# A change to a kernel

A Trainium2 kernel in Tile for eight cores. Each change is traced through the code before it is run; then its result is given, and at the end why.

## The inputs

From the reference program:

~~~python
D_MODEL = 1024
BATCH = 1
SEQ = 256
DEPTH = 2
N_MIXERS = 2
N_POOL_LAYERS = (DEPTH + 1) // 2
N_MOBA_LAYERS = DEPTH // 2
POOL_WINDOWS = (2, 4, 8, 16)
N_POOL_GROUPS = len(POOL_WINDOWS)
POOL_GROUP_DIM = D_MODEL // N_POOL_GROUPS
N_HEADS = 16
HEAD_DIM = D_MODEL // N_HEADS
MOBA_BLOCK = 256
MOBA_TOPK = 3
Q_CHUNK = 32
N_EXPERT_GROUPS = 4
EXPERTS_PER_GROUP = 8
N_EXPERTS = N_EXPERT_GROUPS * EXPERTS_PER_GROUP
EXPERT_TOPK = 2
D_EXPERT = D_MODEL // 4
RMS_EPS = 1e-6
kernel_name = "hybrid_pool_moba_hmoe_adaln"
_drawn_inputs = setup_float32
def setup_float32(seed: int = 0) -> dict:
    key = jax.random.key(0)
    ks = jax.random.split(key, 20)
    D, F, E, G = D_MODEL, D_EXPERT, N_EXPERTS, N_EXPERT_GROUPS
    nrm = lambda k, shape, s: jax.random.normal(k, shape, jnp.float32) * s
    return {
        "x": nrm(ks[0], (BATCH, SEQ, D), 1.0),
        "c": nrm(ks[1], (BATCH, D), 1.0),
        "ada_w": nrm(ks[2], (DEPTH, D, 6 * D), D ** -0.5),
        "ada_b": nrm(ks[3], (DEPTH, 6 * D), 0.02),
        "norm_mix_g": 1.0 + nrm(ks[4], (DEPTH, D), 0.05),
        "norm_ffn_g": 1.0 + nrm(ks[5], (DEPTH, D), 0.05),
        "pool_w": nrm(ks[6], (N_POOL_LAYERS, N_POOL_GROUPS, POOL_GROUP_DIM, POOL_GROUP_DIM), POOL_GROUP_DIM ** -0.5),
        "pool_scale": 1.0 + nrm(ks[7], (N_POOL_LAYERS, D), 0.1),
        "w_qkv": nrm(ks[8], (N_MOBA_LAYERS, D, 3 * D), D ** -0.5),
        "w_o": nrm(ks[9], (N_MOBA_LAYERS, D, D), D ** -0.5),
        "router_group_w": nrm(ks[10], (DEPTH, D, G), D ** -0.5),
        "router_expert_w": nrm(ks[11], (DEPTH, D, E), D ** -0.5),
        "exp_w_gate": nrm(ks[12], (DEPTH, E, D, F), D ** -0.5),
        "exp_w_up": nrm(ks[13], (DEPTH, E, D, F), D ** -0.5),
        "exp_w_down": nrm(ks[14], (DEPTH, E, F, D), F ** -0.5),
        "final_norm_g": 1.0 + nrm(ks[15], (D,), 0.05),
    }
def setup_float32(seed=0):
    import zlib
    import numpy as np
    out = dict(_drawn_inputs(seed))
    spreads = {}
    factors = {}
    for name, (base, spread) in spreads.items():
        noise = np.random.default_rng([zlib.crc32(name.encode()), seed]).standard_normal(out[name].shape)
        drawn = base * np.exp(spread * noise) if base else spread * noise
        out[name] = __import__('jax').numpy.asarray(drawn.astype(out[name].dtype))
    for name, factor in factors.items():
        out[name] = (out[name] * factor).astype(out[name].dtype)
    return out
def setup_inputs():
    return {k: jnp.asarray(v).astype(jnp.bfloat16) for k, v in setup_float32(0).items()}
~~~

## The kernel

This version passes the check below.

~~~python
import contextlib
import numpy as np
import ml_dtypes
import concourse.bass as bass
from concourse import mybir
ACT = mybir.ActivationFunctionType
ALU = mybir.AluOpType
AX = mybir.AxisListType
BF = mybir.dt.bfloat16
F32 = mybir.dt.float32
F16 = mybir.dt.float16
R8 = ("core_a", "core_b", "hbm")
T, D, NT, DT = 256, 1024, 32, 8
WINDOWS = (2, 4, 8, 16)
EPS = 1e-6
def input_shard_spec():
    return {
        "ada_w": (None, None, R8),
        "ada_b": (None, R8),
        "w_o": (None, R8, None),
        "exp_w_gate": (None, R8, None, None),
        "exp_w_up": (None, R8, None, None),
        "exp_w_down": (None, R8, None, None),
    }
def _tables():
    tb = np.zeros((8, 64, 4, NT), np.float32)
    tq = np.zeros((8, 64, NT), np.float16)
    ts = np.zeros((8, 128, 512), np.float32)
    t = np.arange(T)
    for r in range(8):
        tok = np.concatenate([16 * r + np.arange(16), 128 + 16 * r + np.arange(16)])
        win = np.concatenate([16 * r + np.arange(-16, 16), 112 + 16 * r + np.arange(32)])
        same = (win[:, None] == tok[None]).astype(np.float32)
        tq[r] = same
        for g, w in enumerate(WINDOWS):
            cnt = np.minimum(tok + 1, w).astype(np.float32)
            block = np.arange(64)[:, None] // 32 == np.arange(NT)[None] // 16
            band = ((win[:, None] <= tok[None]) & (win[:, None] > tok[None] - w) & (win[:, None] >= 0) & block).astype(np.float32)
            tb[r, :, g] = band / cnt[None] - same
        for e in range(4):
            ts[r, 4 * r + e, 128 * e:128 * (e + 1)] = 1.0
    bf = ml_dtypes.bfloat16
    tk = np.zeros((8, 3, 512), bf)
    for r in range(8):
        for h in range(2):
            v = (t * 2.0 ** (-8.0 * (2 * r + h + 1) / 16)).astype(np.float32)
            for i in range(3):
                tk[r, i, 256 * h:256 * h + 256] = v.astype(bf)
                v = v - v.astype(bf).astype(np.float32)
    q = np.arange(128)
    causal = np.where(q[:, None] >= q[None], 0.0, -1e30).astype(bf)
    core = np.concatenate([tb.reshape(512, -1).view(np.uint16), tq.reshape(512, -1).view(np.uint16)], 1)
    ids = np.concatenate([np.eye(128).astype(bf).view(np.uint16), np.eye(128).astype(np.float16).view(np.uint16), causal.view(np.uint16)], 1)
    return core.view(bf), ts.astype(bf).reshape(1024, -1), tk.reshape(24, 512), ids.view(bf)
def kernel(tc, ins, outs):
    nc = tc.nc
    out = outs[0]
    ncore, nsel, nkey, nid = _tables()
    core_d = nc.inline_tensor(ncore, "tab_core")
    sel_d = nc.inline_tensor(nsel, "tab_sel")
    key_d = nc.inline_tensor(nkey, "tab_key")
    id_d = nc.inline_tensor(nid, "tab_id")
    V, S, P, PE = nc.vector, nc.scalar, nc.gpsimd, nc.tensor
    SY = nc.sync
    H = 16
    with tc.sbuf_pool(name="sb", bufs=1) as sb, tc.psum_pool(name="ps", bufs=1) as psp:
        def bank(dtype=F32):
            return psp.tile([128, 512 if dtype == F32 else 1024], dtype, name="bank", tag="bank", bufs=4)
        def acc_banks(h):
            return [psp.tile([128, 4, 128], F32, name=f"acc{h}{b}", tag=f"acc{h}{b}") for b in range(2)]
        def after(load_, ins_):
            tc.add_manual_dep(load_.ins, ins_.ins.name,
                              mybir.DependencyInfo(mybir.DependencyClass.Sync, mybir.DependencyReason.DATA), reason="pace")
        chain = []
        def load(o, i, gate=None, depth=2, q=SY):
            l = q.dma_start(out=o, in_=i)
            if gate is not None:
                after(l, gate)
            if len(chain) >= depth:
                after(l, chain[-depth])
            chain.append(l)
            return l
        order = tc.manual_schedule(engines={mybir.EngineType.PE, mybir.EngineType.SP})
        order.__enter__()
        warm = S.preload_act_table_set("natural_log_exp_and_others")
        pid = nc.sync.partition_id()
        cv = sb.tile([8, 128], BF, name="cv")
        P.dma_start(out=cv[:], in_=ins["c"][0].rearrange("(k p) -> k p", p=128))
        ada = [sb.tile([128, DT, 768], BF, name=f"ada{l}", tag="ada") for l in range(2)]
        def load_ada(l, hs, q, depth=2):
            for h in hs:
                load(ada[l][:, 2 * h:2 * h + 2, :], ins["ada_w"][l, 256 * h:256 * h + 256, :].rearrange("(k p) f -> p k f", p=128), q=q, depth=depth)
        idt = sb.tile([128, 384], BF, name="idt")
        identb = idt[:, 0:128]
        ident = idt[:, 128:256].bitcast(F16)
        causal = idt[:, 256:384]
        S.dma_start(out=idt[:], in_=id_d[:, :])
        load_ada(0, (0, 1), S, 9)
        x_sb = sb.tile([64, D], BF, name="x_sb")
        for row, n, first in ((0, 16, ((pid + 15) % 16) * 16), (16, 16, pid * 16), (32, 32, pid * 16 + 112)):
            SY.dma_start(out=x_sb[row:row + n, :], in_=ins["x"][0, bass.ds(first, n), :])
        load_ada(0, (2,), SY, 9)
        core = sb.tile([64, 288], BF, name="core")
        SY.dma_start(out=core[:], in_=core_d[bass.ds(pid * 64, 64), :])
        tband = core[:, 0:256].bitcast(F32)
        tsame = core[:, 256:288].bitcast(F16)
        load_ada(0, (3,), SY, 9)
        adab = sb.tile([1, 2, 768], BF, name="adab")
        P.dma_start(out=adab[:], in_=ins["ada_b"][:, :].rearrange("(o l) f -> o l f", o=1))
        vec = sb.tile([48, 128], BF, name="vec")
        VEC = {"nm0": 0, "nm1": 8, "nf0": 16, "nf1": 24, "psc": 32, "fin": 40}
        for row, n, ap in ((0, 16, ins["norm_mix_g"][:, :].rearrange("l (k p) -> (l k) p", p=128)),
                           (16, 16, ins["norm_ffn_g"][:, :].rearrange("l (k p) -> (l k) p", p=128)),
                           (32, 8, ins["pool_scale"][0].rearrange("(k p) -> k p", p=128)),
                           (40, 8, ins["final_norm_g"][:].rearrange("(k p) -> k p", p=128))):
            P.dma_start(out=vec[row:row + n, :], in_=ap)
        pw = sb.tile([128, 4, 2, 256], BF, name="pw", tag="pw")
        load(pw[:], ins["pool_w"][0].rearrange("g (k p) f -> p g k f", p=128))
        wrn = sb.tile([16, 128 * 36], BF, name="wrn")
        SY.dma_start(out=wrn[:, 0:512].rearrange("k (p f) -> k p f", f=4), in_=ins["router_group_w"][:, :, :].rearrange("l (k p) f -> (l k) p f", p=128))
        SY.dma_start(out=wrn[:, 512:4608].rearrange("k (p f) -> k p f", f=32), in_=ins["router_expert_w"][:, :, :].rearrange("l (k p) f -> (l k) p f", p=128))
        wg, wu, wd = ([[None] * 4 for _ in range(2)] for _ in range(3))
        share = {"wg13": "wg00", "wu13": "wu00", "wd12": "pw"}
        def load_w(l, e, what, gate=None):
            nm = f"w{what}{l}{e}"
            src = {"g": "exp_w_gate", "u": "exp_w_up", "d": "exp_w_down"}[what]
            t = sb.tile([128, 2, D] if what == "d" else [128, DT, 256], BF, name=nm, tag=share.get(nm, nm))
            n = (1 if what == "d" else 4)
            for k in range(2):
                load(t[:, n * k:n * k + n, :], ins[src][l, e, 128 * n * k:128 * n * (k + 1)].rearrange("(k p) f -> p k f", p=128), gate=gate, depth=3)
            {"g": wg, "u": wu, "d": wd}[what][l][e] = t
        ones = sb.tile([128, 128], BF, name="ones")
        V.memset(ones[:], 1.0)
        onehalf = sb.tile([1, 2], F16, name="onehalf")
        V.memset(onehalf[:, 0:1], 1.0)
        V.memset(onehalf[:, 1:2], 0.0)
        epsb = sb.tile([128, 1], F32, name="epsb")
        V.memset(epsb[:], EPS)
        oneb = sb.tile([128, 1], F32, name="oneb")
        V.memset(oneb[:], 1.0)
        first_act = []
        def act(**kw):
            a = S.activation(**kw)
            if not first_act:
                tc.add_manual_dep(a.ins, warm.ins.name, mybir.DependencyInfo(mybir.DependencyClass.NoSync, mybir.DependencyReason.DATA), reason="table")
                first_act.append(a)
            return a
        def rsqrt(o, i):
            act(out=o, in_=i, func=ACT.Ln, scale=1.0 / D, bias=epsb[:])
            act(out=o, in_=o, func=ACT.Exp, scale=-0.5)
        mods_r = [sb.tile([128, 48], F32, name=f"mods_r{l}") for l in range(2)]
        hT_r = [[sb.tile([128, 8, DT, H], F16, name=f"hT_r{i}{h}") for h in range(2)] for i in range(3)]
        yr = [[[sb.tile([128, 8, 4, H], F16, name=f"yr{i}{h}{b}") for b in range(2)] for h in range(2)] for i in range(3)]
        ct_r = [[sb.tile([32, 8, H], F16, name=f"ct_r{l}{h}") for h in range(2)] for l in range(2)]
        o_r = [sb.tile([64, 8, 256], BF, name=f"o_r{h}") for h in range(2)]
        shared = [t[:] for t in mods_r + sum(hT_r, []) + sum(sum(yr, []), []) + sum(ct_r, []) + o_r]
        with tc.collective(replica_groups=[list(range(8))], shared_outs=shared, sems=20) as cc:
            sems = list(cc.sems)
            def send(pairs, pat, how="repeat"):
                s = sems.pop(0)
                n = sum(cc.remote_dma_broadcast_einops(d, x_, remote_sem=s, **{how: pat}) for d, x_ in pairs)
                trig = cc.last_trigger
                return trig, lambda: cc.wait_inc(s, n, acquire=[d for d, _ in pairs])
            pv = bank(BF)
            PE.transpose(pv[:, 0:8], cv[:], identb[0:8, 0:8])
            cT = sb.tile([128, 8], F32, name="cT")
            V.tensor_copy(out=cT[:], in_=pv[:, 0:8])
            cn = sb.tile([128, 8], F32, name="cn")
            V.tensor_scalar(out=cn[:], in0=cT[:], scalar1=-1.0, scalar2=80.0, op0=ALU.mult, op1=ALU.min)
            mhi = sb.tile([64, 4, 64], F16, name="mhi")
            V.tensor_copy(out=mhi[:, :, 32:64], in_=tsame.unsqueeze(1).to_broadcast([64, 4, 32]))
            ss = sb.tile([64, 2], F32, name="ss")
            junk = sb.tile([64, 512], BF, name="junk")
            junk2 = sb.tile([64, 512], BF, name="junk2")
            V.scalar_tensor_tensor(out=junk2[:], in0=x_sb[:, 0:512], scalar=1.0, in1=x_sb[:, 0:512], op0=ALU.mult, op1=ALU.mult,
                                   accum_out=ss[:, 0:1])
            act(out=cn[:], in_=cn[:], func=ACT.Exp)
            act(out=junk[:], in_=x_sb[:, 512:1024], func=ACT.Square, accum_out=ss[:, 1:2])
            rs = sb.tile([64, 1], F32, name="rs")
            V.tensor_tensor(out=rs[:], in0=ss[:, 0:1], in1=ss[:, 1:2], op=ALU.add)
            act(out=rs[:], in_=rs[:], func=ACT.Ln, scale=1.0 / D, bias=epsb[0:64])
            act(out=rs[:], in_=rs[:], func=ACT.Exp, scale=-0.5)
            V.tensor_scalar(out=cn[:], in0=cn[:], scalar1=1.0, scalar2=None, op0=ALU.add)
            V.reciprocal(out=cn[:], in_=cn[:])
            ca = sb.tile([128, 8], F32, name="ca")
            V.tensor_tensor(out=ca[:], in0=cT[:], in1=cn[:], op=ALU.mult)
            c2 = sb.tile([128, 8, 2], F16, name="c2")
            V.tensor_copy(out=c2[:, :, 0], in_=ca[:])
            V.tensor_tensor(out=c2[:, :, 1], in0=ca[:], in1=c2[:, :, 0], op=ALU.subtract)
            mlo = sb.tile([64, 4, 32], F16, name="mlo")
            mf = sb.tile([64, 4, 32], F32, name="mf")
            pp = bank()
            ppv = pp[:].rearrange("p (c n) -> p c n", c=8)
            V.tensor_scalar(out=mf[:].rearrange("p g c -> p (g c)"), in0=tband, scalar1=rs[:], scalar2=None, op0=ALU.mult)
            V.tensor_copy(out=mhi[:, :, 0:32], in_=mf[:])
            V.tensor_tensor(out=mlo[:], in0=mf[:], in1=mhi[:, :, 0:32], op=ALU.subtract)
            pms = {}
            def mods_mm(l, ks):
                if l not in pms:
                    pms[l] = bank()
                pm = pms[l]
                for k in ks:
                    for j in range(6):
                        PE.matmul(pm[:, 2 * j:2 * j + 2], lhsT=ada[l][:, k, j * 128:(j + 1) * 128], rhs=c2[:, k, :],
                                  start=(k == 0 and j == 0), stop=False, skip_group_check=True)
            def mods_send(l):
                pm = pms[l]
                for j in range(6):
                    PE.matmul(pm[:, 2 * j:2 * j + 2], lhsT=adab[0:1, l, j * 128:(j + 1) * 128], rhs=onehalf[:], start=False, stop=True, skip_group_check=True)
                my = sb.tile([128, 6], F32, name=f"mymod{l}")
                made = V.tensor_reduce(out=my[:], in_=pm[:, 0:12].rearrange("p (j t) -> p j t", t=2), axis=AX.X, op=ALU.add)
                trig, wait = send([(mods_r[l][:].rearrange("p (r j) -> p r j", r=8), my[:])], "R p j -> S p R j")
                wait()
                return made
            def mcol(l, m):
                return mods_r[l][:, m * 8:(m + 1) * 8]
            def b_dt(v, n=H):
                return v.unsqueeze(2).to_broadcast([128, DT, n])
            def b_tok(v, n=H):
                return v.unsqueeze(1).to_broadcast([128, DT, n])
            def warm(n):
                dummy = psp.tile([128, 4, 128], F32, name="dummy", tag="acc11")
                for _ in range(n):
                    PE.matmul(dummy[:, 0:2, :].rearrange("p a b -> p (a b)"), lhsT=ones[:], rhs=idt[:, 0:256], start=True, stop=True)
            mods_mm(0, range(4))
            for ct in range(8):
                xs = x_sb[:, ct * 128:(ct + 1) * 128]
                PE.matmul(ppv[:, ct, :], lhsT=xs, rhs=mhi[:, ct // 2, :], start=(ct == 0), stop=False, skip_group_check=True)
                PE.matmul(ppv[:, ct, 0:32], lhsT=xs, rhs=mlo[:, ct // 2, :], start=False, stop=True, skip_group_check=True)
            xT = sb.tile([128, DT, NT], F32, name="xT")
            S.copy(out=xT[:], in_=ppv[:, :, 32:64])
            mods_mm(0, range(4, DT))
            trig0 = mods_send(0)
            for what, e in (("g", 0), ("u", 0), ("g", 1), ("u", 1)):
                load_w(0, e, what, trig0 if e == 0 else None)
            sel = sb.tile([32, 512], BF, name="sel")
            SY.dma_start(out=sel[:], in_=sel_d[bass.ds(pid * 128, 32), :])
            kpos = sb.tile([3, 512], BF, name="kpos")
            SY.dma_start(out=kpos[:], in_=key_d[bass.ds(pid * 3, 3), :])
            for what, e in (("d", 0), ("g", 2), ("u", 2), ("d", 1), ("g", 3), ("u", 3), ("d", 2), ("d", 3)):
                load_w(0, e, what)
            load_ada(1, range(4), SY)
            wqkv = sb.tile([128, DT, 3, 128], BF, name="wqkv")
            for m in range(3):
                load(wqkv[:, :, m, :], ins["w_qkv"][0][:, bass.ds(pid * 128 + m * 1024, 128)].rearrange("(k p) f -> p k f", p=128))
            wo = sb.tile([128, D], BF, name="wo")
            load(wo[:], ins["w_o"][0])
            for what, e in (("g", 0), ("u", 0), ("g", 1), ("u", 1), ("d", 0), ("d", 1), ("g", 2), ("u", 2), ("g", 3), ("u", 3), ("d", 2), ("d", 3)):
                load_w(1, e, what)
            wr = sb.tile([128, 36, 2, DT], BF, name="wr")
            prw = bank(BF)
            def wr_t(fs):
                for f in fs:
                    src = wrn[:, 0:512].rearrange("k (p f) -> k p f", f=4)[:, :, f] if f < 4 else wrn[:, 512:4608].rearrange("k (p f) -> k p f", f=32)[:, :, f - 4]
                    PE.transpose(prw[:, 16 * f:16 * f + 16], src, identb[0:16, 0:16])
            pv = bank(BF)
            PE.transpose(pv[:, 0:48], vec[:], identb[0:48, 0:48])
            vT = sb.tile([128, 48], F32, name="vT")
            V.tensor_copy(out=vT[:], in_=pv[:, 0:48])
            def vcol(nm):
                return vT[:, VEC[nm]:VEC[nm] + 8]
            def affine(l, which):
                m_sh, m_sc, nm = (0, 1, f"nm{l}") if which == "m" else (3, 4, f"nf{l}")
                a = sb.tile([128, 8], F32, name=f"A{l}{which}")
                V.scalar_tensor_tensor(out=a[:], in0=mcol(l, m_sc), scalar=1.0, in1=vcol(nm), op0=ALU.add, op1=ALU.mult)
                return a[:], mcol(l, m_sh)
            wr_t(range(20))
            early = tc.manual_schedule(engines={mybir.EngineType.DVE, mybir.EngineType.Activation})
            early.__enter__()
            a0, _ = affine(0, "m")
            pb = sb.tile([128, DT, NT], F16, name="pb")
            V.tensor_tensor(out=pb[:], in0=ppv[:, :, 0:32], in1=b_dt(a0, NT), op=ALU.mult)
            gp = sb.tile([128, 8], F32, name="gp")
            V.tensor_tensor(out=gp[:], in0=mcol(0, 2), in1=vcol("psc"), op=ALU.mult)
            af0 = affine(0, "f")
            py = bank()
            pyv = py[:, 0:256].rearrange("p (c n) -> p c n", c=8)
            for ct in range(8):
                g, m = ct // 2, ct % 2
                for k in range(2):
                    PE.matmul(pyv[:, ct, :], lhsT=pw[:, g, k, m * 128:(m + 1) * 128], rhs=pb[:, 2 * g + k, :], start=(k == 0), stop=(k == 1))
            warm(3)
            def residual(x, y, gain, nm):
                t = sb.tile([128, DT, H], F32, name=f"t_{nm}", tag="t_n", bufs=2)
                V.tensor_tensor(out=t[:], in0=y, in1=b_dt(gain), op=ALU.mult)
                xn = sb.tile([128, DT, H], F32, name=f"x_{nm}")
                V.tensor_tensor(out=xn[:], in0=x, in1=t[:], op=ALU.add)
                return xn[:]
            def stat1(x, a, nm):
                sq = sb.tile([128, DT, H], BF, name=f"sq_{nm}", tag="sq_n", bufs=2)
                act(out=sq[:], in_=x, func=ACT.Square)
                xa = sb.tile([128, DT, H], F32, name=f"xa_{nm}", tag="xa_n", bufs=2)
                V.tensor_tensor(out=xa[:], in0=x, in1=b_dt(a), op=ALU.mult)
                return sq, xa
            def stat2(sq, nm):
                p = bank()
                for k in range(DT):
                    PE.matmul(p[:, 0:H], lhsT=ones[:], rhs=sq[:, k, :], start=(k == 0), stop=(k == DT - 1))
                r = sb.tile([128, H], F32, name=f"r_{nm}")
                rsqrt(r[:], p[:, 0:H])
                return r
            def norm_send(i, h, st, b, nm):
                sq, xa = st
                return norm_apply(i, h, stat2(sq, nm), xa, b, nm)
            def norm_apply(i, h, r, xa, b, nm):
                hh = sb.tile([128, DT, H], F32, name=f"h_{nm}", tag="h_n", bufs=2)
                V.tensor_tensor(out=hh[:], in0=xa[:], in1=b_tok(r[:]), op=ALU.mult)
                hb = sb.tile([128, DT, H], F16, name=f"hb_{nm}")
                V.tensor_tensor(out=hb[:], in0=hh[:], in1=b_dt(b), op=ALU.add)
                trig, wait = send([(hT_r[i][h][:].rearrange("p r m c -> p r (m c)"), hb[:].rearrange("p m c -> p (m c)"))], "R p f -> S p R f")
                def low():
                    h2 = sb.tile([128, DT, H], F32, name=f"h2_{nm}", tag="h2_n", bufs=2)
                    V.tensor_tensor(out=h2[:], in0=hh[:], in1=b_dt(b), op=ALU.add)
                    lo = sb.tile([128, DT, H], F16, name=f"lo_{nm}")
                    V.tensor_tensor(out=lo[:], in0=h2[:], in1=hb[:], op=ALU.subtract)
                    return lo
                return wait, hb, low
            def router_a(l, h, hb, lo):
                nn = f"{l}{h}"
                pr = bank()
                for n, (src, k) in enumerate([(s_, k) for s_ in (hb, lo) for k in range(DT)]):
                    PE.matmul(pr[0:H, 0:36], lhsT=src[:, k, :], rhs=wr[:, :, l, k], start=(n == 0), stop=(n == 15))
                return pr
            def router_c(l, h, pr):
                nn = f"{l}{h}"
                lg = sb.tile([H, 36], F32, name=f"lg{nn}")
                V.tensor_copy(out=lg[:], in_=pr[0:H, 0:36])
                ngm = sb.tile([H, 1], F32, name=f"ngm{nn}")
                V.tensor_reduce(out=ngm[:], in_=lg[:, 0:4], axis=AX.X, op=ALU.max, negate=True)
                ge = sb.tile([H, 4], F32, name=f"ge{nn}")
                gs = sb.tile([H, 1], F32, name=f"gs{nn}")
                act(out=ge[:], in_=lg[:, 0:4], func=ACT.Exp, bias=ngm[:], accum_out=gs[:])
                off = sb.tile([H, 4], F32, name=f"off{nn}")
                V.tensor_scalar(out=off[:], in0=lg[:, 0:4], scalar1=ngm[:], scalar2=0.0, op0=ALU.add, op1=ALU.is_lt)
                em = sb.tile([H, 4, 8], F32, name=f"em{nn}")
                V.scalar_tensor_tensor(out=em[:], in0=off[:].unsqueeze(2).to_broadcast([H, 4, 8]), scalar=-1e30,
                                       in1=lg[:, 4:36].rearrange("p (g e) -> p g e", g=4), op0=ALU.mult, op1=ALU.add)
                emf = em[:].rearrange("p g e -> p (g e)")
                top = sb.tile([H, 8], F32, name=f"top{nn}")
                V.max(out=top[:], in_=emf)
                nv1 = sb.tile([H, 1], F32, name=f"nv1{nn}")
                V.tensor_scalar(out=nv1[:], in0=top[:, 0:1], scalar1=-1.0, scalar2=None, op0=ALU.mult)
                ex = sb.tile([H, 32], F32, name=f"ex{nn}")
                act(out=ex[:], in_=emf, func=ACT.Exp, bias=nv1[:])
                exm = sb.tile([H, 32], F32, name=f"exm{nn}")
                es = sb.tile([H, 1], F32, name=f"es{nn}")
                V.scalar_tensor_tensor(out=exm[:], in0=emf, scalar=top[:, 1:2], in1=ex[:], op0=ALU.is_ge, op1=ALU.mult, accum_out=es[:])
                den = sb.tile([H, 1], F32, name=f"den{nn}")
                V.tensor_tensor(out=den[:], in0=es[:], in1=gs[:], op=ALU.mult)
                V.reciprocal(out=den[:], in_=den[:])
                cw = sb.tile([H, 32], F16, name=f"cw{nn}")
                V.tensor_scalar(out=cw[:], in0=exm[:], scalar1=den[:], scalar2=None, op0=ALU.mult)
                return cw
            def router_b(l, h, cw):
                pt = bank(F16)
                PE.transpose(pt[0:32, 0:H], cw[:], ident[0:H, 0:H])
                ctw = sb.tile([32, H], F16, name=f"ctw{l}{h}")
                made = V.tensor_copy(out=ctw[:], in_=pt[0:32, 0:H])
                trig, wait = send([(ct_r[l][h][:], ctw[:])], "R p f -> S p R f")
                wait()
                return made
            cbs = {}
            def spread_w(l, h):
                cb = sb.tile([128, 4, 128], F16, name=f"cb{l}{h}", tag=f"cb{h}")
                p = bank()
                for e in range(4):
                    PE.matmul(p[:, e * 128:(e + 1) * 128], lhsT=sel[:, 128 * e:128 * (e + 1)], rhs=ct_r[l][h][:].rearrange("p r c -> p (r c)"),
                              start=(e == 0), stop=True, skip_group_check=True)
                V.tensor_copy(out=cb[:].rearrange("p e t -> p (e t)"), in_=p[:])
                cbs[l, h] = cb
            def moe(l, hT):
                acc, pb_, he, s2s, seen = {}, {}, {}, {}, set()
                def g(e, h, ms=(0, 1)):
                    p = pb_[e, h, ms[0]] = bank()
                    for m in ms:
                        for (w_, o) in ((wg, 0), (wu, 2)):
                            for k in range(DT):
                                PE.matmul(p[:, (o + m) * 128:(o + m + 1) * 128], lhsT=w_[l][e][:, k, m * 128:(m + 1) * 128], rhs=hT[h][:, :, k, :],
                                          start=(m == ms[0] and o == 0 and k == 0), stop=(k == 7), skip_group_check=True)
                def s(e, h, ms=(0, 1)):
                    p = pb_.pop((e, h, ms[0]))
                    n = len(ms) * 128
                    gg, uu = p[:, 128 * ms[0]:128 * ms[0] + n], p[:, 256 + 128 * ms[0]:256 + 128 * ms[0] + n]
                    t = sb.tile([128, n], F32, name="moe_t", tag="moe_t", bufs=2)
                    act(out=t[:], in_=gg, func=ACT.Exp, scale=-1.0)
                    act(out=t[:], in_=t[:], func=ACT.Ln, bias=oneb[:])
                    act(out=t[:], in_=t[:], func=ACT.Exp, scale=-1.0)
                    s1 = sb.tile([128, n], F32, name="moe_s1", tag="moe_s1", bufs=2)
                    V.tensor_tensor(out=s1[:], in0=t[:], in1=gg, op=ALU.mult)
                    s2 = sb.tile([128, len(ms), 128], F16, name="moe_s2", tag="moe_s2", bufs=5)
                    V.tensor_tensor(out=s2[:].rearrange("p m t -> p (m t)"), in0=s1[:], in1=uu, op=ALU.mult)
                    s2s[e, h, ms[0]] = s2
                def w(e, h, ms=(0, 1)):
                    s2 = s2s.pop((e, h, ms[0]))
                    o = sb.tile([128, len(ms), 128], F16, name="moe_he", tag=f"moe_he{len(ms)}", bufs=3)
                    V.tensor_tensor(out=o[:], in0=s2[:], in1=cbs[l, h][:, e:e + 1, :].to_broadcast([128, len(ms), 128]), op=ALU.mult)
                    for i, m in enumerate(ms):
                        he[e, h, m] = o[:, i, :]
                def d(e, h, ks=(0, 1)):
                    if h not in acc:
                        acc[h] = acc_banks(h)
                    for k, m in [(k, m) for k in ks for m in range(DT)]:
                        PE.matmul(acc[h][m // 4][:, m % 4, :], lhsT=wd[l][e][:, k, m * 128:(m + 1) * 128], rhs=he[e, h, k],
                                  start=((h, m // 4) not in seen), stop=(e == 3 and k == 1), skip_group_check=True)
                        seen.add((h, m // 4))
                return acc, {"g": g, "s": s, "w": w, "d": d}
            def play(prog, fs):
                for it in prog:
                    if isinstance(it, list):
                        with tc.manual_schedule(engines={mybir.EngineType.DVE}):
                            play(it, fs)
                        continue
                    if callable(it):
                        it()
                        continue
                    for tok in it.split():
                        e, h = int(tok[1]), int(tok[2])
                        ms = (("ab".index(tok[3]),),) if tok[3:] else ()
                        for f in {"G": "gs"}.get(tok[0], tok[0]):
                            fs[f](e, h, *ms)
            def evac_send(acc, i, h):
                pairs = []
                for b in range(2):
                    ys = sb.tile([128, 8, 4, H], F16, name=f"ys{i}{h}{b}", tag=f"ys{h}{b}")
                    src = acc[b][:].rearrange("p m (s c) -> p s m c", s=8)
                    made = (V.tensor_copy if b == 0 else S.copy)(out=ys[:], in_=src)
                    pairs.append((yr[i][h][b][:].rearrange("p r m c -> p r (m c)"), ys[:].rearrange("p s m c -> p s (m c)")))
                return *send(pairs, "R p S f -> S p R f", how="rearrange"), made
            def collect(i, h):
                p = bank()
                for b in range(2):
                    for r in range(8):
                        PE.matmul(p[:, b * 64:(b + 1) * 64], lhsT=ident, rhs=yr[i][h][b][:, r].rearrange("p m c -> p (m c)"),
                                  start=(b == 0 and r == 0), stop=(r == 7), skip_group_check=True)
                return p[:, 0:128].rearrange("p (m c) -> p m c", m=8)
            X1, X2, X3, X4, st, ns, cw, wt, af, lo = ({} for _ in range(10))
            af["f0"] = af0
            def norm(i, h, nm, aff, low=False):
                ns[i, h] = norm_send(i, h, st[h], aff[1], f"{nm}{h}")
            def lowp(i, h):
                lo[i, h] = ns[i, h][2]()
            def rA(l, h):
                i = 2 * l
                cw[l, h] = router_a(l, h, ns[i, h][1], lo[i, h])
            def rC(l, h):
                cw[l, h] = router_c(l, h, cw[l, h])
            def rB(l, h):
                router_b(l, h, cw[l, h])
            def F(f, *a):
                return lambda: f(*a)
            def res(X, src, y, gain, aff, nm, h):
                X[h] = residual(src, y, gain, f"{nm}{h}")
                st[h] = stat1(X[h], aff, f"s{nm}{h}")
            def half(t, h):
                return t[:, :, H * h:H * h + H]
            res(X1, half(xT, 0), half(pyv, 0), gp[:], af0[0], "1", 0)
            X1[1] = residual(half(xT, 1), half(pyv, 1), gp[:], "11")
            norm(0, 0, "f0", af0)
            wr_t(range(20, 36))
            V.tensor_copy(out=wr[:].rearrange("p f l k -> p (f l k)"), in_=prw[:, 0:576])
            st[1] = stat1(X1[1], af0[0], "s11")
            lowp(0, 0)
            norm(0, 1, "f0", af0)
            lowp(0, 1)
            rA(0, 0)
            early.__exit__(None, None, None)
            rC(0, 0)
            for h in range(2):
                ns[0, h][0]()
            acc, fs = moe(0, hT_r[0])
            def modulate1():
                mods_mm(1, (6, 7))
                mods_send(1)
            def out0(h):
                wt["y", 0, h] = evac_send(acc[h], 0, h)
            def in0(h):
                wt["y", 0, h][1]()
                X2[h] = residual(X1[h], collect(0, h), mcol(0, 5), f"2{h}")
                sq = sb.tile([128, DT, H], BF, name=f"sq_m1{h}", tag="sq_n", bufs=2)
                act(out=sq[:], in_=X2[h], func=ACT.Square)
                st[h] = sq
            def pre1a(h):
                st[h] = stat2(st[h], f"m1{h}")
            def pre1b(h):
                if h == 0:
                    af["m"], af["f"] = affine(1, "m"), affine(1, "f")
                xa = sb.tile([128, DT, H], F32, name=f"xa_m1{h}", tag="xa_n", bufs=2)
                V.tensor_tensor(out=xa[:], in0=X2[h], in1=b_dt(af["m"][0]), op=ALU.mult)
                ns[1, h] = norm_apply(1, h, st[h], xa, af["m"][1], f"m1{h}")
                ns[1, h][0]()
            qT, kT, vv = [], [], []
            def qkv(h):
                p = bank()
                for m in range(3):
                    for k in range(DT):
                        PE.matmul(p[:, m * 128:(m + 1) * 128], lhsT=wqkv[:, k, m, :], rhs=hT_r[1][h][:, :, k, :],
                                  start=(m == 0 and k == 0), stop=(k == DT - 1), skip_group_check=True)
                t = [sb.tile([128, 128], F16, name=f"qkv{h}{m}") for m in range(3)]
                S.mul(out=t[0][:], in_=p[:, 0:128], mul=0.125)
                V.tensor_copy(out=t[1][:], in_=p[:, 128:256])
                S.copy(out=t[2][:], in_=p[:, 256:384])
                qT.append(t[0]); kT.append(t[1]); vv.append(t[2])
            pns = {}
            def scores(h):
                n = 128 * (h + 1)
                ps_ = [a[:].rearrange("p m t -> p (m t)") for a in acc_banks(h)]
                for hh in range(2):
                    c = slice(64 * hh, 64 * hh + 64)
                    for j in range(h + 1):
                        o = ps_[hh][:, 128 * j:128 * (j + 1)]
                        PE.matmul(o, lhsT=qT[h][c, :], rhs=kT[j][c, :], start=(j == 0), stop=False, skip_group_check=True)
                for hh in range(2):
                    PE.matmul(ps_[hh][:, 0:n], lhsT=ones[0:3, :], rhs=kpos[:, 256 * hh:256 * hh + n], start=False, stop=False, skip_group_check=True)
                    PE.matmul(ps_[hh][:, n - 128:n], lhsT=identb, rhs=causal, start=False, stop=True, skip_group_check=True)
                pv_ = bank(F16)
                PE.transpose(pv_[:, 0:128], vv[h][:], ident)
                nm = sb.tile([128, 2], F32, name=f"nm{h}")
                for hh in range(2):
                    V.tensor_reduce(out=nm[:, hh:hh + 1], in_=ps_[hh][:, 0:n], axis=AX.X, op=ALU.max, negate=True)
                pns[h] = ps_, nm, pv_
            def exps(h):
                n = 128 * (h + 1)
                ps_, nm, pv_ = pns[h]
                sm = sb.tile([128, 2], F32, name=f"sm{h}")
                pe = sb.tile([128, 2, n], F16, name=f"pe{h}")
                for hh in range(2):
                    act(out=pe[:, hh, :], in_=ps_[hh][:, 0:n], func=ACT.Exp, bias=nm[:, hh:hh + 1], accum_out=sm[:, hh:hh + 1])
                v = sb.tile([128, 128], F16, name=f"v{h}")
                V.tensor_copy(out=v[:], in_=pv_[:, 0:128])
                vv[h] = v
                pns[h] = pe, sm
            def soft(h):
                n = 128 * (h + 1)
                pe, sm = pns[h]
                rc = sb.tile([128, 2], F32, name=f"rc{h}")
                V.reciprocal(out=rc[:], in_=sm[:])
                pn = sb.tile([128, 2, n], F16, name=f"pn{h}")
                for hh in range(2):
                    V.tensor_scalar(out=pn[:, hh, :], in0=pe[:, hh, :], scalar1=rc[:, hh:hh + 1], scalar2=None, op0=ALU.mult)
                pns[h] = pn
            def attend_t(h):
                pn, n = pns[h], 128 * (h + 1)
                ptp = bank(F16)
                for hh in range(2):
                    for j in range(h + 1):
                        PE.transpose(ptp[:, hh * n + 128 * j:hh * n + 128 * (j + 1)], pn[:, hh, 128 * j:128 * (j + 1)], ident)
                pt = sb.tile([128, 2 * n], F16, name=f"pt{h}")
                V.tensor_copy(out=pt[:], in_=ptp[:, 0:2 * n])
                pns[h] = pt
            def attend_v(h):
                pt, n = pns[h], 128 * (h + 1)
                po = bank()
                for hh in range(2):
                    c = slice(64 * hh, 64 * hh + 64)
                    for j in range(h + 1):
                        PE.matmul(po[c, 0:128], lhsT=vv[j][:, c], rhs=pt[:, hh * n + 128 * j:hh * n + 128 * (j + 1)],
                                  start=(j == 0), stop=(j == h), skip_group_check=True)
                oT = sb.tile([128, 128], F16, name=f"oT{h}")
                V.tensor_copy(out=oT[:], in_=po[:, 0:128])
                pns[h] = oT
            def attend_o(h):
                oT = pns[h]
                a = acc_banks(h)
                for m in range(DT):
                    PE.matmul(a[m // 4][:, m % 4, :], lhsT=wo[:, m * 128:(m + 1) * 128], rhs=oT[:], start=(m % 4 == 0), stop=True, skip_group_check=True)
                wt["o", h] = evac_send(a, 1, h)
            def in1(h):
                wt["o", h][1]()
                X3[h] = residual(X2[h], collect(1, h), mcol(1, 2), f"3{h}")
                st[h] = stat1(X3[h], af["f"][0], f"f1{h}")
            def pre2(h):
                norm(2, h, "f1", af["f"])
                ns[2, h][0]()
            play(["g00", F(rB, 0, 0), F(rA, 0, 1), F(rC, 0, 1), "g10", F(spread_w, 0, 0), "s00 w00 s10 g20", F(rB, 0, 1), "d00 w10 s20 d10 w20 G01a g30a s30a g30b s30b d20 w30a w30b d30a",
                  F(spread_w, 0, 1), "d30b", F(out0, 0),
                  "G11", F(in0, 0), F(mods_mm, 1, (0, 1, 2, 3)), "g01b", F(mods_mm, 1, (4, 5)), [F(modulate1), F(pre1a, 0), "w11 w01a d11 d01a g21a", F(pre1b, 0),
                  "s01b s21a w01b G21b"], F(qkv, 0), "d01b g31a", F(scores, 0), F(exps, 0), "s31a w21a w21b g31b", F(soft, 0), F(attend_t, 0), "d21", F(attend_v, 0), "s31b", F(attend_o, 0),
                  "w31a w31b d31a d31b", F(in1, 0), F(out0, 1), F(pre2, 0), F(lowp, 2, 0), F(in0, 1), F(rA, 1, 0), F(pre1a, 1), F(pre1b, 1)], fs)
            acc, fs = moe(1, hT_r[2])
            def finish(h):
                sq, xa = st[h]
                pt = bank(F16)
                for k in range(2):
                    PE.transpose(pt[0:64, k * 128:(k + 1) * 128], xa[:, k].rearrange("p t q -> p (t q)"), ident)
                p = bank()
                for m in range(DT):
                    PE.matmul(p[0:64, 0:1], lhsT=sq[:, m, :, :].rearrange("p t q -> p (t q)"), rhs=ones[:, 0:1], start=(m == 0), stop=(m == DT - 1))
                r = sb.tile([64, 1], F32, name=f"r_o{h}")
                act(out=r[:], in_=p[0:64, 0:1], func=ACT.Ln, scale=1.0 / D, bias=epsb[0:64])
                act(out=r[:], in_=r[:], func=ACT.Exp, scale=-0.5)
                lo["o", h] = pt, r
            def store(h):
                pt, r = lo["o", h]
                orow = sb.tile([64, 256], BF, name=f"orow{h}")
                V.tensor_scalar(out=orow[:], in0=pt[0:64, 0:256], scalar1=r[:], scalar2=None, op0=ALU.mult)
                send([(o_r[h][:], orow[:])], "R p f -> S p R f")[1]()
                for k, q in enumerate((SY, S if h else SY)):
                    q.dma_start(out=out[0][128 * h + 64 * k:128 * h + 64 * k + 64, :].rearrange("(r t) (q f) -> (t q) r f", t=H, q=4), in_=o_r[h][:, 4 * k:4 * k + 4, :])
            def out2(h):
                wt["y", 1, h] = evac_send(acc[h], 2, h)
            def in2(h):
                wt["y", 1, h][1]()
                X4[h] = residual(X3[h], collect(2, h), mcol(1, 5), f"4{h}")
                sq = sb.tile([128, DT, H, 4], BF, name=f"sq_o{h}")
                act(out=sq[:], in_=X4[h].unsqueeze(3).to_broadcast([128, DT, H, 4]), func=ACT.Square)
                xa = sb.tile([128, 2, H, 4], F16, name=f"xa_o{h}")
                V.tensor_tensor(out=xa[:].rearrange("p c t q -> p q c t"), in0=X4[h].rearrange("p (q c) t -> p q c t", c=2),
                                in1=vcol("fin").rearrange("p (q c) -> p q c", c=2).unsqueeze(3).to_broadcast([128, 4, 2, H]), op=ALU.mult)
                st[h] = sq, xa
            play(["g00", F(rC, 1, 0), "s00 G10a", F(qkv, 1), F(rB, 1, 0), "g10b", F(scores, 1), "s10b", F(exps, 1), "g20a", F(soft, 1), F(spread_w, 1, 0), "g20b", F(attend_t, 1), "w00 g30a", F(attend_v, 1),
                  "s20a s20b w10a w10b d00", F(attend_o, 1), "s30a g30b s30b w20a w20b d10a d10b", F(in1, 1), "d20a d20b", F(pre2, 1), "w30a w30b d30a d30b", F(lowp, 2, 1), F(rA, 1, 1), F(rC, 1, 1), F(out2, 0), F(warm, 3),
                  "g01", F(rB, 1, 1), "s01 g11", F(spread_w, 1, 1), "w01 s11 g21 s21 d01", F(in2, 0), "w11 d11 g31a", F(finish, 0), "s31a g31b s31b w21 d21", F(store, 0), "w31a w31b d31a d31b",
                  F(out2, 1)], fs)
            in2(1)
            finish(1)
            store(1)
            order.__exit__(None, None, None)
~~~

## The check

Each version is built for the chip and then run in the instruction-level simulator with its race detector on. The run must end, and the outputs must be finite and agree with the reference within bounds. A version can fail by a data race, a semaphore race, a deadlock, NaN or inf, wrong values, a read of memory that it has not written, or a refusal by the build. The simulator fills memory that was never written with NaN and refuses most reads of bytes that still belong to an earlier tile. Tile gives a tile its slot at its first write; tiles of one tag take their slots in the order in which the code first writes them, while other ready work may be reordered; a deadlock over slots is found when the kernel is built.

## Change 1, to the kernel above

~~~diff
--- before.py
+++ after.py
@@ -94,7 +94,7 @@
         identb = idt[:, 0:128]
         ident = idt[:, 128:256].bitcast(F16)
         causal = idt[:, 256:384]
-        S.dma_start(out=idt[:], in_=id_d[:, :])
+        P.dma_start(out=idt[:], in_=id_d[:, :])
         load_ada(0, (0, 1), S, 9)
         x_sb = sb.tile([64, D], BF, name="x_sb")
         for row, n, first in ((0, 16, ((pid + 15) % 16) * 16), (16, 16, pid * 16), (32, 32, pid * 16 + 112)):
@@ -127,7 +127,7 @@
             t = sb.tile([128, 2, D] if what == "d" else [128, DT, 256], BF, name=nm, tag=share.get(nm, nm))
             n = (1 if what == "d" else 4)
             for k in range(2):
-                load(t[:, n * k:n * k + n, :], ins[src][l, e, 128 * n * k:128 * n * (k + 1)].rearrange("(k p) f -> p k f", p=128), gate=gate, depth=3)
+                load(t[:, n * k:n * k + n, :], ins[src][l, e, 128 * n * k:128 * n * (k + 1)].rearrange("(k p) f -> p k f", p=128), gate=gate, depth=4 if l == 0 and e > 1 else 3)
             {"g": wg, "u": wu, "d": wd}[what][l][e] = t
         ones = sb.tile([128, 128], BF, name="ones")
         V.memset(ones[:], 1.0)
@@ -222,15 +222,14 @@
                 dummy = psp.tile([128, 4, 128], F32, name="dummy", tag="acc11")
                 for _ in range(n):
                     PE.matmul(dummy[:, 0:2, :].rearrange("p a b -> p (a b)"), lhsT=ones[:], rhs=idt[:, 0:256], start=True, stop=True)
-            mods_mm(0, range(4))
+            mods_mm(0, range(DT))
+            trig0 = mods_send(0)
             for ct in range(8):
                 xs = x_sb[:, ct * 128:(ct + 1) * 128]
                 PE.matmul(ppv[:, ct, :], lhsT=xs, rhs=mhi[:, ct // 2, :], start=(ct == 0), stop=False, skip_group_check=True)
                 PE.matmul(ppv[:, ct, 0:32], lhsT=xs, rhs=mlo[:, ct // 2, :], start=False, stop=True, skip_group_check=True)
             xT = sb.tile([128, DT, NT], F32, name="xT")
             S.copy(out=xT[:], in_=ppv[:, :, 32:64])
-            mods_mm(0, range(4, DT))
-            trig0 = mods_send(0)
             for what, e in (("g", 0), ("u", 0), ("g", 1), ("u", 1)):
                 load_w(0, e, what, trig0 if e == 0 else None)
             sel = sb.tile([32, 512], BF, name="sel")
@@ -239,10 +238,10 @@
             SY.dma_start(out=kpos[:], in_=key_d[bass.ds(pid * 3, 3), :])
             for what, e in (("d", 0), ("g", 2), ("u", 2), ("d", 1), ("g", 3), ("u", 3), ("d", 2), ("d", 3)):
                 load_w(0, e, what)
-            load_ada(1, range(4), SY)
+            load_ada(1, range(4), SY, 3)
             wqkv = sb.tile([128, DT, 3, 128], BF, name="wqkv")
             for m in range(3):
-                load(wqkv[:, :, m, :], ins["w_qkv"][0][:, bass.ds(pid * 128 + m * 1024, 128)].rearrange("(k p) f -> p k f", p=128))
+                load(wqkv[:, :, m, :], ins["w_qkv"][0][:, bass.ds(pid * 128 + m * 1024, 128)].rearrange("(k p) f -> p k f", p=128), depth=3)
             wo = sb.tile([128, D], BF, name="wo")
             load(wo[:], ins["w_o"][0])
             for what, e in (("g", 0), ("u", 0), ("g", 1), ("u", 1), ("d", 0), ("d", 1), ("g", 2), ("u", 2), ("g", 3), ("u", 3), ("d", 2), ("d", 3)):
@@ -264,7 +263,7 @@
                 a = sb.tile([128, 8], F32, name=f"A{l}{which}")
                 V.scalar_tensor_tensor(out=a[:], in0=mcol(l, m_sc), scalar=1.0, in1=vcol(nm), op0=ALU.add, op1=ALU.mult)
                 return a[:], mcol(l, m_sh)
-            wr_t(range(20))
+            wr_t(range(30))
             early = tc.manual_schedule(engines={mybir.EngineType.DVE, mybir.EngineType.Activation})
             early.__enter__()
             a0, _ = affine(0, "m")
@@ -279,7 +278,7 @@
                 g, m = ct // 2, ct % 2
                 for k in range(2):
                     PE.matmul(pyv[:, ct, :], lhsT=pw[:, g, k, m * 128:(m + 1) * 128], rhs=pb[:, 2 * g + k, :], start=(k == 0), stop=(k == 1))
-            warm(3)
+            warm(5)
             def residual(x, y, gain, nm):
                 t = sb.tile([128, DT, H], F32, name=f"t_{nm}", tag="t_n", bufs=2)
                 V.tensor_tensor(out=t[:], in0=y, in1=b_dt(gain), op=ALU.mult)
@@ -456,15 +455,15 @@
             res(X1, half(xT, 0), half(pyv, 0), gp[:], af0[0], "1", 0)
             X1[1] = residual(half(xT, 1), half(pyv, 1), gp[:], "11")
             norm(0, 0, "f0", af0)
-            wr_t(range(20, 36))
+            wr_t(range(30, 36))
             V.tensor_copy(out=wr[:].rearrange("p f l k -> p (f l k)"), in_=prw[:, 0:576])
             st[1] = stat1(X1[1], af0[0], "s11")
             lowp(0, 0)
+            warm(5)
             norm(0, 1, "f0", af0)
             lowp(0, 1)
-            rA(0, 0)
             early.__exit__(None, None, None)
-            rC(0, 0)
+            warm(7)
             for h in range(2):
                 ns[0, h][0]()
             acc, fs = moe(0, hT_r[0])
@@ -571,11 +570,11 @@
             def pre2(h):
                 norm(2, h, "f1", af["f"])
                 ns[2, h][0]()
-            play(["g00", F(rB, 0, 0), F(rA, 0, 1), F(rC, 0, 1), "g10", F(spread_w, 0, 0), "s00 w00 s10 g20", F(rB, 0, 1), "d00 w10 s20 d10 w20 G01a g30a s30a g30b s30b d20 w30a w30b d30a",
+            play(["g00", F(rA, 0, 0), F(rC, 0, 0), F(rA, 0, 1), F(rC, 0, 1), "s00 g10", F(rB, 0, 0), F(rB, 0, 1), "s10 g20", F(spread_w, 0, 0), "w00 d00 w10 s20 d10 w20 G01a g30a s30a g30b s30b d20 w30a w30b d30a",
                   F(spread_w, 0, 1), "d30b", F(out0, 0),
                   "G11", F(in0, 0), F(mods_mm, 1, (0, 1, 2, 3)), "g01b", F(mods_mm, 1, (4, 5)), [F(modulate1), F(pre1a, 0), "w11 w01a d11 d01a g21a", F(pre1b, 0),
-                  "s01b s21a w01b G21b"], F(qkv, 0), "d01b g31a", F(scores, 0), F(exps, 0), "s31a w21a w21b g31b", F(soft, 0), F(attend_t, 0), "d21", F(attend_v, 0), "s31b", F(attend_o, 0),
-                  "w31a w31b d31a d31b", F(in1, 0), F(out0, 1), F(pre2, 0), F(lowp, 2, 0), F(in0, 1), F(rA, 1, 0), F(pre1a, 1), F(pre1b, 1)], fs)
+                  "s01b s21a w01b G21b"], F(qkv, 0), "d01b", F(scores, 0), F(exps, 0), "G31a G31b", F(soft, 0), F(attend_t, 0), "w21a w21b d21a", F(attend_v, 0), "d21b", F(attend_o, 0),
+                  "w31a w31b d31a d31b", F(in1, 0), F(out0, 1), F(pre2, 0), F(lowp, 2, 0), F(in0, 1), F(warm, 3), F(rA, 1, 0), F(pre1a, 1), F(pre1b, 1), F(warm, 5)], fs)
             acc, fs = moe(1, hT_r[2])
             def finish(h):
                 sq, xa = st[h]
@@ -584,7 +583,7 @@
                     PE.transpose(pt[0:64, k * 128:(k + 1) * 128], xa[:, k].rearrange("p t q -> p (t q)"), ident)
                 p = bank()
                 for m in range(DT):
-                    PE.matmul(p[0:64, 0:1], lhsT=sq[:, m, :, :].rearrange("p t q -> p (t q)"), rhs=ones[:, 0:1], start=(m == 0), stop=(m == DT - 1))
+                    PE.matmul(p[0:64, 0:1], lhsT=sq[:, m, :].unsqueeze(2).to_broadcast([128, H, 4]), rhs=ones[:, 0:1], start=(m == 0), stop=(m == DT - 1))
                 r = sb.tile([64, 1], F32, name=f"r_o{h}")
                 act(out=r[:], in_=p[0:64, 0:1], func=ACT.Ln, scale=1.0 / D, bias=epsb[0:64])
                 act(out=r[:], in_=r[:], func=ACT.Exp, scale=-0.5)
@@ -601,8 +600,8 @@
             def in2(h):
                 wt["y", 1, h][1]()
                 X4[h] = residual(X3[h], collect(2, h), mcol(1, 5), f"4{h}")
-                sq = sb.tile([128, DT, H, 4], BF, name=f"sq_o{h}")
-                act(out=sq[:], in_=X4[h].unsqueeze(3).to_broadcast([128, DT, H, 4]), func=ACT.Square)
+                sq = sb.tile([128, DT, H], BF, name=f"sq_o{h}")
+                act(out=sq[:], in_=X4[h], func=ACT.Square)
                 xa = sb.tile([128, 2, H, 4], F16, name=f"xa_o{h}")
                 V.tensor_tensor(out=xa[:].rearrange("p c t q -> p q c t"), in0=X4[h].rearrange("p (q c) t -> p q c t", c=2),
                                 in1=vcol("fin").rearrange("p (q c) -> p q c", c=2).unsqueeze(3).to_broadcast([128, 4, 2, H]), op=ALU.mult)
@@ -611,6 +610,7 @@
                   "s20a s20b w10a w10b d00", F(attend_o, 1), "s30a g30b s30b w20a w20b d10a d10b", F(in1, 1), "d20a d20b", F(pre2, 1), "w30a w30b d30a d30b", F(lowp, 2, 1), F(rA, 1, 1), F(rC, 1, 1), F(out2, 0), F(warm, 3),
                   "g01", F(rB, 1, 1), "s01 g11", F(spread_w, 1, 1), "w01 s11 g21 s21 d01", F(in2, 0), "w11 d11 g31a", F(finish, 0), "s31a g31b s31b w21 d21", F(store, 0), "w31a w31b d31a d31b",
                   F(out2, 1)], fs)
+            warm(10)
             in2(1)
             finish(1)
             store(1)
~~~

### Trace

1. Hunks in order.
 - `idt` is loaded from queue `P` instead of `S`.
 - `load_w` uses depth 4 for layer 0, experts 2 and 3.
 - `mods_mm(0, ...)` and `mods_send(0)` move ahead of the `ppv` matmuls (tag `bank`, buffer `mods_r0`, first semaphore).
 - `load_ada(1)` and `wqkv` take depth 3.
 - `wr_t` splits 30 and 6 instead of 20 and 16 (`prw`).
 - There are more `warm` calls on tag `acc11`.
 - `rA(0,0)` and `rC(0,0)` move into `play`.
 - The layer-0 program is reordered (`bank`, `moe_s2`, `moe_he1`).
 - `sq_o` shrinks to `[128, DT, H]`, and `lhsT` becomes a broadcast view.
 - `warm(10)` is added before `in2(1)`.

2. `P.dma_start(out=idt[:], in_=id_d[:, :])` is a plain bf16 copy, 128 partitions by 768 bytes, with no cast and no transpose. The Trainium skill's DMA page lets GpSimd issue plain DMAs. Its first readers are the `cv` transpose through `identb` and the later `ident` and `causal` uses, all through the same tile, so Tile adds the wait. It closes.

3. Chain depths. `if len(chain) >= depth: after(l, chain[-depth])` at depth 4 points at the load four back, which always precedes in the list, so the edge goes backwards. A looser pace removes no data edge: `ada1` still waits for the release of `ada0` by its slot. The last reads of `ada0` are in `mods_mm(0, range(DT))`, which now comes earlier. No cycle arises.

4. Does moving `mods_send(0)` ahead of `ppv` break slots or a semaphore? First writes of `bank` on PE in order: `pv`(cv), `pms[0]`, `pp`, `pv`(vec), `prw`, `py`. The old order is the same, because `mods_mm(0, range(4))` also preceded `ppv`. With four slots, cv's `pv` is freed by `cT`, `pms[0]` by the `my` reduce, and vec's `pv` by `vT`, so `py` gets a slot. `start` is set only at k=0, j=0, and the remaining 47 k-j pairs and the bias matmuls add after it in queue order, so the sums are right. `send` pops its semaphores in code order, and mods 0 is still the first pop, the same on each core. The data sent depends on `c` and `ada0` alone, so no core needs another core's `ppv` work before sending. `trig0` still exists before `load_w`.

5. `prw`: `wr_t(range(30))` fills columns 0 to 479 and `wr_t(range(30, 36))` fills 480 to 575. The copy reads `prw[:, 0:576]` after both. Sixteen bf16 columns by 36 is 576, so every column is written.

6. Added `warm` calls. `dummy` has tag `acc11` and one slot. Nothing reads it, and its operands `ones` and `idt[:, 0:256]` were written early. The calls with 5, 5 and 7 precede every `acc_banks(1)` and follow each other on PE. In the first `play`, `F(warm, 3)` follows `F(out0, 1)`: the layer-0 `acc11` is read by `S.copy` there, and that copy needs only `d31b`, already earlier on PE. So PE waits for a copy that does not wait for PE's later work. `F(warm, 5)` comes before `scores(1)` takes `acc10` and `acc11`. `warm(10)` comes after `out2(1)`, with the same shape. Could a warm fall while `acc[1]` is still accumulating? From `d11` to `d31b` no `warm` occurs. The name `warm` also held the table preload, used inside `act` only on the first call; that call, `act(out=cn[:]...)`, still precedes `def warm`.

7. Router move. `lo[0,0]` and `lo[0,1]` are made in the early block, and `wr` is copied there. `rA(0,0)` now sits after `g00`; then `rC(0,0)`, `rA(0,1)`, `rC(0,1)`, `s00`, `g10`, `rB(0,0)`, `rB(0,1)`. Slots: g00 takes 1, rA00 takes 2, rA01 takes 3, g10 takes 4. `rB(0,0)` needs one back: g00's is freed by `s00`, rA00's by the `lg` copy, rA01's likewise, and none of these needs a later PE instruction. `rB(0,1)`, g20 and the spread bank follow as `s10` frees g10. `router_a`'s result in `cw[l, h]` is replaced by `rC` before `rB` reads it. `spread_w(0,0)` reads `ct_r[0][0]` after the `wait()` inside `router_b`. It holds together.

8. Tokens `G31a G31b`, `d21a`, `d21b`: `G` expands to g and s, with `ms=(0,)` or `(1,)`. `g` starts its group at `m == ms[0]`, so each half gets a bank and a start of its own; `s` pops key `(3,1,0)` or `(3,1,1)`. For `d`, the third argument is `ks`, so `d21a` reads `he[2,1,0]` and `d21b` reads `he[2,1,1]`, both made by `w21a w21b` just before. Eight m values by two k are still covered once.

9. Rings there. `moe_s2` holds 21a, 21b, 31a, 31b: four of five. `moe_he1` has three slots: 01b is freed by `d01b`, then 21a, 21b, 31a; 31b needs 21a free, and `d21a` is earlier on PE than `d31a`. Earlier, s00, s10, then s20 after `w00` stays within five. Banks after `scores(0)`: `pv_`, 31a, 31b and `ptp` fill four; `po` gets one because `exps` copies `pv_` out and the s steps free 31a and 31b. `attend_o(0)` reuses `acc00` and `acc01` after `exps` reads the scores.

10. `finish`: `sq[:, m, :].unsqueeze(2).to_broadcast([128, H, 4])` gives steps 1 and 0 over 16 by 4, so 64 stationary columns in (t q) order, the order the old tile stored. The result in `p[0:64, 0:1]` is identical. Might the stationary operand refuse a zero step or three dims? Its partitions come from dim 0 and later dims are element steps, as the SBUF page of the Trainium skill has it; bf16 is allowed and the column count is 64. Moving operands such as `hT[h][:, :, k, :]` are already multi-dimensional, against a flat output. Nothing printed refuses a zero step, though whether the builder has a shape check on `lhsT` is not shown. `act(out=sq[:], in_=X4[h], ...)` matches shapes, and the tile shrinks.

11. Weighing: every slot wait points backwards on PE, each semaphore keeps its place in the list, and the sums are unchanged. The riskiest new access is the broadcast `lhsT`, closed by the 64-column shape matching `p[0:64, 0:1]`; next is the `acc11` reuse, closed by `F(out0, 1)` coming before `F(warm, 3)`. The forecast is a pass, with a small remainder for a builder refusal or a slot deadlock.

Verdict before the run: it passes the check (chance of passing: 83 in 100).

### Result

The version was refused by the build.

~~~text
AssertionError: matmul: the stationary operand (lhsT) lowers to [[128, 128], [1, 16], [0, 4]], which must be a [K, M] pattern with exactly one free dimension (got 3 dims including the partition dim); slice or rearrange lhsT so its free dims merge (the compiler back end: "RHS AP can only have one free dimension")
~~~

## Trying a fix

The message says that the `lhsT` in `finish` lowers to a partition dim plus [1, 16] and [0, 4]. `sq[:, m, :].unsqueeze(2).to_broadcast([128, H, 4])` repeats each of 16 tokens 4 times; element steps 1 and 0 cannot merge into one step over 64 columns. Change 1 set this off by shrinking `sq_o` to `[128, DT, H]` and making the repeats in the stationary view, where only one free dimension is allowed. A repair that keeps `sq` as the `lhsT` of this matmul has to supply 64 stored columns in (t q) order, since `r` scales the 64 partitions of `pt`. Storing the four copies in the Square of `in2` does it without another tile or pass, so the three `sq_o` lines go back together; the rest of the change stays. No other printed `lhsT` keeps two unmergeable free dims.

~~~diff
--- before.py
+++ after.py
@@ -584,5 +584,5 @@
                 p = bank()
                 for m in range(DT):
-                    PE.matmul(p[0:64, 0:1], lhsT=sq[:, m, :].unsqueeze(2).to_broadcast([128, H, 4]), rhs=ones[:, 0:1], start=(m == 0), stop=(m == DT - 1))
+                    PE.matmul(p[0:64, 0:1], lhsT=sq[:, m, :, :].rearrange("p t q -> p (t q)"), rhs=ones[:, 0:1], start=(m == 0), stop=(m == DT - 1))
                 r = sb.tile([64, 1], F32, name=f"r_o{h}")
                 act(out=r[:], in_=p[0:64, 0:1], func=ACT.Ln, scale=1.0 / D, bias=epsb[0:64])
@@ -601,6 +601,6 @@
                 wt["y", 1, h][1]()
                 X4[h] = residual(X3[h], collect(2, h), mcol(1, 5), f"4{h}")
-                sq = sb.tile([128, DT, H], BF, name=f"sq_o{h}")
-                act(out=sq[:], in_=X4[h], func=ACT.Square)
+                sq = sb.tile([128, DT, H, 4], BF, name=f"sq_o{h}")
+                act(out=sq[:], in_=X4[h].unsqueeze(3).to_broadcast([128, DT, H, 4]), func=ACT.Square)
                 xa = sb.tile([128, 2, H, 4], F16, name=f"xa_o{h}")
                 V.tensor_tensor(out=xa[:].rearrange("p c t q -> p q c t"), in0=X4[h].rearrange("p (q c) t -> p q c t", c=2),
~~~

For each m the stored tile gives 16 by 4 adjacent elements, which merge to step 1 over 64, so `lhsT` has one free dimension. The two tiles return to 1024 bytes a partition each, as in the passing kernel, and no other tile grew. The refusal came while the code was traced, so a slot deadlock from the new program order or the added `warm` calls could still have been hidden. The bank and ring counts point backwards on PE, which makes a pass likely. Chance of passing: 88 in 100.

The patched version passed the check.

The run confirms that the stored copies cure the refusal and that the reordered programs and added `warm` calls pass together; no hunk was tested alone, and the patched version was not run on a chip. Given up is one part of the change, the smaller `sq_o` tiles and their Square over 128 elements a partition. A place to mend that would keep them, at the price of another tile and pass, is a copy from `sq` into a four-fold tile ahead of the matmul in `finish`; no run shown tried it.

## Why change 1 failed

The deciding rule comes from the message: a stationary operand is a `[K, M]` pattern with one free dimension. Before the change the dense tile `[128, DT, H, 4]` protected the line: `(t q)` had steps 4 and 1 with an inner count of 4, and 4 = 1 × 4.

On a chip. The build refuses this version, so no program exists and nothing reaches a chip.

The trace in hindsight. Step 10 went wrong. It wrote out the right pattern, "steps 1 and 0 over 16 by 4", asked whether the operand might refuse it, and, though it granted that a shape check on `lhsT` "is not shown", leaned on "later dims are element steps". That sentence of the SBUF page says where partitions come from; it does not grant a stationary operand several free dimensions. The support from `hT[h][:, :, k, :]` concerned `rhs`, the moving operand, which says nothing of `lhsT`.

The printed code gave a warning: the old line flattened `sq` with `rearrange("p t q -> p (t q)")`, and the other stationary operands, such as `lhsT=src[:, k, :]` and `lhsT=w_[l][e][:, k, m * 128:(m + 1) * 128]`, each have one free dimension. The replaced flattening was the thing to question.

Step 4 also says that the data sent depends on `c` and `ada0` alone; `mods_send` adds the bias `adab` as well, which is equally local and played no part in the refusal. Step 11 named the right access but closed it by column count alone. Its forecast that the slots and sums hold agrees with the run of the patched version.

To carry over. When a change turns a matmul's `lhsT` into a broadcast or multi-dimensional view, write its step and count pairs and check that the free dimensions merge into one; a multi-dimensional `rhs` elsewhere is no evidence for `lhsT`.
